# A change to a kernel

A Trainium2 kernel in raw Bass. Each change is traced through the code before it is run; then its result is given, and at the end why.

## The inputs

From the reference program:

~~~python
D_MODEL = 1024
BATCH = 1
SEQ = 256
DEPTH = 2
CTX_LEN = 256
GRID_W = 64
CONV_DIM = 512
CONV_K = 31
NA_HEADS = 8
HEAD_DIM = 64
NA_DIM = NA_HEADS * HEAD_DIM
NA_KH_MAX = 8
NA_KW = 16
ROPE_THETA = 10000.0
FFN_DIM = 2816
FFN_CONV_K = 3
N_BRANCH = 2
EPS = 1e-6
GLU_END = 2 * CONV_DIM
QKV_END = GLU_END + 3 * NA_DIM
IN_DIM = QKV_END + N_BRANCH * D_MODEL
N_META = 16
A_HEAD_DIM = 64
A_W = D_MODEL // 2
A_HEADS = A_W // A_HEAD_DIM
IDX_HEADS = 8
IDX_DIM = 64
TOPK_MAX = 256
B_HEAD_DIM = 64
B_HALF = B_HEAD_DIM // 2
B_W = D_MODEL // 4
B_HEADS = B_W // B_HEAD_DIM
C_HEAD_DIM = 64
C_W = D_MODEL // 4
C_HEADS = C_W // C_HEAD_DIM
RET_CHUNK = 128
ROPE_BASE = 10000.0
REL_BUCKETS = 32
REL_MAX_DIST = 128
D_FF = 4 * D_MODEL
Q_BLOCK = 128
IN_SIZES = (A_W, A_W, A_W, IDX_HEADS * IDX_DIM, IDX_DIM, IDX_HEADS, B_W, B_W, B_W, C_W, C_W, C_W, C_W)
IN_COLS = sum(IN_SIZES)
_first_inputs = second_inputs
_narrow_inputs = second_inputs
_drawn_inputs = setup_inputs
def setup_inputs(seed=0):
    out = dict(first_inputs(seed))
    for name, value in second_inputs(seed + 1).items():
        if name != "x":
            out[name + "_2"] = value
    return out
def setup_inputs(seed=0):
    import zlib
    import numpy as np
    out = dict(_drawn_inputs(seed))
    spreads = {}
    factors = {'na_rpb': 4.416, 'diff_lambda_2': 3.727}
    for name, (base, spread) in spreads.items():
        noise = np.random.default_rng([zlib.crc32(name.encode()), seed]).standard_normal(out[name].shape)
        drawn = base * np.exp(spread * noise) if base else spread * noise
        out[name] = jnp.asarray(drawn.astype(out[name].dtype))
    for name, factor in factors.items():
        out[name] = (out[name] * factor).astype(out[name].dtype)
    return out
~~~

## The kernel

This version passes the check below. Parts that the changes do not touch are left out, as marked.

~~~python
import math
from contextlib import ExitStack
import concourse.bass as bass
import numpy as np
from concourse import mybir
F32 = mybir.dt.float32
F32R = mybir.dt.float32r
ALU = mybir.AluOpType
ACT = mybir.ActivationFunctionType
AXX = mybir.AxisListType.X
P = 128
D = 1024
DC = D // P
SEQ = 256
CTX = 256
DEPTH = 2
# ... lines 17 to 19 left out
GRID_W = 64
# ... lines 21 to 24 left out
HD = 64
QC = HEADS * HD // P
FF_C = 2816 // P
RPB_PAD = 128
T_BOTH = SEQ + CTX
META = 16
T2 = SEQ + META
TOPK = 64
A_HEADS = 8
IDX_HEADS = 8
B_HEADS = 4
C_HEADS = 4
FF2_C = 4 * D // P
N1, N2, N0 = META + P, T2, META
S1, S2, S0 = 0, N1, N1 + N2
# ... lines 40 to 42 left out
RING = 4
# ... lines 44 to 53 left out
N_SLABS = DEPTH * (L1_SLABS + L2_SLABS)
# ... lines 55 to 66 left out
PRM2_N = _n
# ... lines 68 to 75 stand in the diff
TAB_N = _n
def lambda_init(layer):
    return 0.8 - 0.6 * math.exp(-0.3 * layer)
def build(nc, A, out, marks):
# ... lines 80 to 93 left out
    def done(name, key, by=1):
        s = sem(GROUP.get(name, name))
        counts[GROUP.get(name, name)] += by
        assert (name, key) not in seen, (name, key)
        seen[name, key] = counts[GROUP.get(name, name)]
        return s, by
    def again(name, n):
        counts[name] += n
    def after(name, key, plus=0):
        at_ = SAME.get(name, name)
        return sem(GROUP.get(at_, at_)), marks.get((name, key), 1) + plus
    with ctx:
        top = [16512]
        def at(name, shape, dt, offset):
            t = nc.alloc_sbuf_tensor_at(name, [P, *shape], dt, offset=offset)
            return t[(slice(None),) * (len(shape) + 1)]
        def sb(name, shape, dt=F32):
            n = int(np.prod(shape)) * 4
            t = at(name, shape, dt, top[0])
            top[0] += -(-n // 32) * 32
            assert top[0] <= nc.sbuf_usable_end, name
            return t
        bank = [ctx.enter_context(nc.psum_tensor(f"bank{i}", [P, 512], F32)) for i in range(8)]
        lin, aux = bank[0:4], bank[4:8]
# ... lines 118 to 124 stand in the diff
        cvec = sb("cvec", [DC, 2])
        cth = sb("cth", [DC, 2])
# ... lines 127 to 131 left out
        eps = sb("eps", [8])
        sq = sb("sq", [2, 512])
        nb_at = top[0]
        nb = sb("nb", [4, 512])
        nt, nr = nb[:, 0:2, :], nb[:, 2:4, :]
        work = top[0]
# ... lines 138 to 146 left out
        glu_t = at("glu_t", [2, 512], F32, work)
        dn_hi = at("dn_hi", [2, 512], F32R, nb_at)
# ... lines 149 to 156 stand in the diff
        h_at = top[0]
        h_hi = sb("h_hi", [DC, T_BOTH], F32R)
# ... lines 159 to 172 left out
        V = sb("V", [4, 512])
# ... lines 174 to 182 left out
        end1 = top[0]
        cos1, sin1, win = tab1[:, 0:SEQ], tab1[:, SEQ:2 * SEQ], tab1[:, 2 * SEQ:2 * SEQ + GRID_W]
        o = h_at
# ... lines 186 to 197 stand in the diff
        o = g_at
        pj = at("pj", [L2_FRONT, T2], F32, o)
        V2 = at("V2", [3, 1024], F32, o + L2_FRONT * T2 * 4)
# ... lines 201 to 204 left out
        o_lo = at("o_lo", [DC, T2], F32R, o + DC * T2 * 4)
# ... lines 206 to 215 stand in the diff
        bc_r = pj[:, QCR:QCR + 4, :]
        vec = at("vec", [VLEN], F32, cv_at)
# ... lines 218 to 227 stand in the diff
            a, b = PRM1[name]
# ... lines 229 to 233 left out
        first = {}
        n = 0
        for kind, size in (("l1", L1_SLABS), ("l2", L2_SLABS)):
# ... lines 237 to 240 left out
        def streams(ap, layer, lo=0, hi=SEQ):
# ... lines 242 to 261 left out
        def unit_steps(t, others):
            steps = []
# ... lines 264 to 271 left out
        L2_PLAN = [("slab", c) for c in range(KI, QCR)] + [("wi", 0)]
        for n, c in enumerate(range(QCR, QB)):
            L2_PLAN += [("slab", c), ("index", 2 * n), ("index", 2 * n + 1)]
        for q in range(4):
# ... lines 276 to 289 stand in the diff
            if st[0] in ("slab", "vals"):
# ... lines 291 to 296 stand in the diff
            return slice(META if layer and not key else 0, T2)
# ... lines 298 to 301 left out
        def l2_bank(step):
            at_ = L2_AT[step[0], step[1], 0] if step[0] == "vals" else L2_AT[step]
            return at_ % 4
# ... lines 305 to 313 left out
        def _(sp):
# ... lines 315 to 382 left out
            for layer in range(DEPTH):
# ... lines 384 to 393 left out
                if layer == 0:
                    up_slab = gate + 4 * DC
                    loads(up_slab + 1)
                    sp.wait_ge(*after("merged", (0, DC - 1)))
                    tb = A["tables"]
                    sp.dma_start(oneh[0:32, 0, :], tb[0:32, TAB["onehot"][0]:TAB["onehot"][1]]).then_inc(*done("vec_in", 0, 16))
                    sp.dma_start(oneh[0:12, 1, :], tb[0:12, TAB["vmask"][0]:TAB["vmask"][1]]).then_inc(*done("vec_in", 1, 16))
                    sp.dma_start(relb[0:32, :], A["rel_bias"]).then_inc(*done("vec_in", 2, 16))
# ... lines 402 to 404 left out
                else:
                    down_slab = first["l2", 0] - FF_C
                    loads(down_slab + 7)
# ... lines 408 to 429 stand in the diff
            for r in range(2):
# ... lines 431 to 433 left out
            for c in range(DC):
                sp.wait_ge(*after("out_ready", c))
                sp.dma_start(out[c * P:(c + 1) * P, :], nb[:, c % 4, 0:SEQ]).then_inc(*done(f"stored{c % 4}", c, 16))
            for c in range(DC - 4, DC):
                sp.wait_ge(*after(f"stored{c % 4}", c))
# ... lines 439 to 441 left out
        def _(pool):
            def rest(q, it=None):
                plus = 0 if it is None else it * 8
                pool.wait_ge(sem("w_hi_ready"), q + 1 + plus)
                s = q % RING
                for p in range(LO_PIECES):
# ... lines 448 to 459 stand in the diff
            def round_weights(q, it=None):
# ... lines 461 to 469 left out
                    nxt[0] += 1
# ... lines 471 to 477 stand in the diff
            act.dma_start(tab1[:, :], tb[:, TAB["cos1"][0]:TAB["win"][1]]).then_inc(*done("tab1_in", 0, 16))
            act.dma_start(prm2[:, :, :], A["prm2"]).then_inc(*done("const2_in", 0, 16))
            act.dma_start(fin_g[:, :, :], A["fin_g"]).then_inc(*done("const2_in", 1, 16))
            act.wait_ge(*after("const_in", 1))
            act.activation(cth[:, :, :], cvec[:, :, :], ACT.Tanh, scale=0.5).then_inc(*done("c_tanh", 0))
            def ada_copy(g):
                act.wait_ge(sem("ada_slab_read"), ADA_GROUP * ADA_UNIT * (g + 1))
# ... lines 485 to 492 stand in the diff
                        ahead(slab + c)
# ... lines 494 to 497 left out
                    dst = rinv[:, 0:T] if not summed and c == 0 else sq[:, c % 2, 0:T]
                    act.activation(dst, X_[:, c, 0:T], ACT.Square).then_inc(*done("norm_sq", (tag, c)))
# ... lines 500 to 709 left out
            def network2(layer):
# ... lines 711 to 715 left out
                ahead(s)
# ... lines 717 to 727 stand in the diff
                        ahead(s + L2_AT[step])
# ... lines 729 to 735 stand in the diff
                            copy(pj[:, c, cols], ps, scale=scale).then_inc(*done("p2_out", (layer, c)))
                    elif kind == "vals":
                        ahead(s + L2_AT[step])
                        if step[2] == 3:
                            for tt in range(3):
                                n = P if tt else META
# ... lines 742 to 747 stand in the diff
                            act.wait_ge(*after("index_sum", (layer, k - 2)))
                        act.activation(relu2[:, k % 2, :], aux[k % 2][:, 0:N1 + N2], ACT.Relu)\
                            .then_inc(*done("index_relu", (layer, k)))
                    elif kind == "S" and UNITS[k][0] != "c":
# ... lines 752 to 756 left out
                        for t, (lo, n) in enumerate(tiles2(layer)):
                            m = 3 * (k % 3) + t
                            act.activation(p2[:, k % 3, lo:lo + n], aux[k % 2][:, lo:lo + n], ACT.Exp,
                                           bias=small[:, m:m + 1], accum_out=small[:, 9 + m:10 + m])\
                                .then_inc(*done("exp2", (layer, k, t)))
                    elif kind == "T" and UNITS[k][0] != "c" and UNITS[k][0::2] != ("b", 0):
# ... lines 763 to 770 stand in the diff
                        r = slice((h % 2) * HD, (h % 2) * HD + HD)
                        if name == "a":
                            dst = o_hi[r, h // 2, cols2(layer)]
                        else:
                            dst = bc_raw[r, h // 2 + (2 if name == "c" else 0), cols2(layer)]
                        copy(dst, aux[3][r, cols2(layer)]).then_inc(*done("unit_out", (layer, k)))
                    elif kind == "bc_square":
                        act.wait_ge(*after("gate2", (layer, GC + 1)))
                        act.wait_ge(*after("unit_out", (layer, C_HEADS + 2 * B_HEADS - 1)))
# ... lines 780 to 788 stand in the diff
                    elif kind == "mix" and k == 0:
# ... lines 790 to 792 left out
                for c in range(DC):
# ... lines 794 to 799 left out
                    dst = ff_sum if c == 0 else sq[:, c % 2, 0:T2]
                    act.activation(dst, H[:, c, :], ACT.Square).then_inc(*done("norm_sq", (tag, c)))
# ... lines 802 to 846 left out
        def _(pe):
            readers = {}
            def claim(b):
                if b in readers:
                    pe.wait_ge(*after(*readers.pop(b)))
# ... lines 852 to 1181 left out
            def network2(layer):
# ... lines 1183 to 1189 left out
                for step in L2_PLAN:
                    kind, k = step[0:2]
                    if kind == "slab":
# ... lines 1193 to 1195 left out
                        else:
                            chunk(s + L2_AT[step], l2_bank(step), T2, u_hi, u_lo, (layer, "p2", k), reader,
                                  t0=cols2(layer, is_key(k)).start)
                        if QCR < k < QB:
                            rope2(layer, k - 1)
                    elif kind == "vals":
# ... lines 1202 to 1204 left out
                        for j in range(2):
                            kk = 2 * q + j
                            wh, wl = (w[:, i % RING, j * 512:(j + 1) * 512] for w in (w_hi, w_lo))
                            for tt in range(3):
# ... lines 1209 to 1211 left out
                                t0 = 0 if tt == 0 else META + (tt - 1) * P
                                a, al = (x[:, kk, t0:t0 + P] for x in (u_hi, u_lo))
# ... lines 1214 to 1219 left out
                        if q == 3:
                            for tt in range(3):
# ... lines 1222 to 1243 stand in the diff
                            .then_inc(*done("index_dot", (layer, k)))
                        readers[4 + k % 2] = ("index_relu", (layer, k))
# ... lines 1246 to 1248 left out
                        turn2(layer, k)
# ... lines 1250 to 1261 stand in the diff
                for m in range(RING - 1):
# ... lines 1263 to 1319 left out
            def mix2(layer, s, m, ks):
# ... lines 1321 to 1326 left out
                elif m == 0:
                    pe.wait_ge(*after("unit_lo", (layer, A_HEADS - 1)))
# ... lines 1329 to 1334 left out
            def scores2(layer, t):
                name, h, c = UNITS[t]
                r = slice((h % 2) * HD + 32 * c, (h % 2) * HD + 32 * c + (32 if name == "b" else HD))
                Q, K = {"a": (QA, KA), "b": (QB, KB), "c": (QCR, KCR)}[name]
                q, kk = pj[r, Q + h // 2, :], pj[r, K + h // 2, :]
# ... lines 1340 to 1352 stand in the diff
                o = aux[t % 2]
                pe.matmul(o[:, S1:S1 + N1], q[:, META:META + P], kk[:, 0:N1], start=True, stop=True)
                mm = pe.matmul(o[:, S2:S2 + N2], q[:, META + P:T2], kk[:, 0:N2], start=True, stop=True)
                if layer == 0:
                    mm = pe.matmul(o[:, S0:S0 + N0], q[:, 0:P], kk[:, 0:N0], start=True, stop=True)
                mm.then_inc(*done("score2", (layer, t)))
# ... lines 1359 to 1388 stand in the diff
            pe.wait_ge(*after("c_silu", 0))
            for layer in range(DEPTH):
# ... lines 1391 to 1395 left out
        def _(dve):
            def tt(o, a, b, op):
                return dve.tensor_tensor(o, a, b, op)
            def ts(o, a, s1, op0, s2=None, op1=None):
                if op1 is None:
                    return dve.tensor_scalar(o, a, s1, None, op0)
                return dve.tensor_scalar(o, a, s1, s2, op0, op1)
            def stt(o, a, s, b, op0, op1):
                return dve.scalar_tensor_tensor(out=o, in0=a, scalar=s, in1=b, op0=op0, op1=op1)
            def inverse(ap, root, name, key):
                dve.wait_ge(*after(root, key))
                dve.reciprocal(ap, ap).then_inc(*done(name, key))
                dve.wait_ge(*after(name, key))
# ... lines 1409 to 1416 left out
                def rest(c):
                    dve.wait_ge(*after("norm_hi", (tag, c)))
                    for st, cols in streams_:
                        h = hi[:, c, cols].bitcast(F32)
                        if shift is None:
                            i = tt(lo[:, c, cols], nb[:, c % 4, cols], h, ALU.subtract)
                        else:
                            i = stt(lo[:, c, cols], nb[:, c % 4, cols], shift(c, st), h, ALU.add, ALU.subtract)
                        i.then_inc(*(done("norm_lo", (tag, c)) if st == streams_[-1][0] else done("norm_lo_part", (tag, c))))
# ... lines 1426 to 1546 left out
                def rest(h):
                    r = slice((h % 2) * HD, (h % 2) * HD + HD)
                    dve.wait_ge(*after("attn_hi", (layer, h)))
                    tt(at_lo[r, h // 2, 0:T], aux[3][r, 0:T], at_hi[r, h // 2, 0:T].bitcast(F32), ALU.subtract)\
                        .then_inc(*done("attn_lo", (layer, h)))
# ... lines 1552 to 1720 left out
            def rope2(layer, c):
# ... lines 1722 to 1724 left out
                tt(aux[1][:, cols], aux[1][:, cols], sin2[:, cols], ALU.mult).then_inc(*done("rope2_part", (layer, c)))
# ... lines 1726 to 1732 left out
                tt(src, aux[1][:, cols], src, ALU.add).then_inc(*done("rope2_out", (layer, c)))
            def biased_max(layer, t):
# ... lines 1735 to 1737 left out
                if t == C_HEADS:
                    dve.wait_ge(*after("bias2_in", (layer, len(tiles2(layer)) - 1)))
# ... lines 1740 to 1750 stand in the diff
                        .then_inc(*done("max2", (layer, t, n_)))
            def probabilities(layer, t):
                name, h, comp = UNITS[t]
                if name == "c":
                    if layer == 0:
                        dve.wait_ge(*after("tab2_in", 1))
# ... lines 1757 to 1765 stand in the diff
                dve.wait_ge(*after("exp2", (layer, t, last)))
                dve.reciprocal(small[:, 18 + m:19 + m + last], small[:, 9 + m:10 + m + last]).then_inc(*done("recip2", (layer, t)))
                dve.wait_ge(*after("recip2", (layer, t)))
                if name == "b" and comp:
                    ts(small[:, 18 + m:19 + m + last], small[:, 18 + m:19 + m + last], lam[:, 5:6], ALU.mult).then_inc(*done("recip2b", (layer, t)))
                    dve.wait_ge(*after("recip2b", (layer, t)))
                for n_, (lo, n) in enumerate(tiles2(layer)):
                    pr = p2[:, t % 3, lo:lo + n]
# ... lines 1774 to 1780 left out
            def network2(layer):
# ... lines 1782 to 1801 left out
                tt(lam[:, 4:5], lam[:, 3:4], lam[:, 2:3], ALU.subtract).then_inc(*done("lam_part", (layer, 2)))
                dve.wait_ge(*after("lam_part", (layer, 2)))
                ts(lam[:, 5:6], lam[:, 4:5], lam_i, ALU.subtract).then_inc(*done("lam_part", (layer, 3)))
                a = PRM2["dnorm"][0]
# ... lines 1806 to 1813 stand in the diff
                    dve.wait_ge(*after("unit_out", (layer, t)))
                    tt(o_lo[r, h // 2, cols2(layer)], aux[3][r, cols2(layer)], o_hi[r, h // 2, cols2(layer)].bitcast(F32), ALU.subtract)\
                        .then_inc(*done("unit_lo", (layer, h)))
                for step in VECTOR_PLAN:
# ... lines 1818 to 1827 stand in the diff
                        for t, (lo, n) in enumerate(((S1, N1), (S2, N2))):
                            w = wis[:, 8 * t + h:8 * t + h + 1]
# ... lines 1830 to 1837 left out
                        if h == IDX_HEADS - 1:
                            dve.wait_ge(*after("index_sum", (layer, h)))
                            tt(score[:, :], score[:, :], causal, ALU.add).then_inc(*done("top", (layer, 0)))
                            dve.wait_ge(*after("top", (layer, 0)))
                    elif kind == "top":
# ... lines 1843 to 1850 left out
                        if r == TOPK // 8 - 1:
                            ts(nsel[:, :], score[:, :], TAKEN / 2, ALU.is_gt, NEG, ALU.mult).then_inc(*done("selected", layer))
                            dve.wait_ge(*after("selected", layer))
                    elif kind == "slab":
                        if QCR < k < QB:
                            rope2(layer, k - 1)
                        if k >= GC:
                            dve.wait_ge(*after("p2_out", (layer, k)))
# ... lines 1859 to 1865 left out
                    elif kind == "T":
# ... lines 1867 to 1878 stand in the diff
                        else:
                            i = stt(nr[:, c % 2, cols], nt[:, c % 2, cols], par2(layer, "rnorm", c - 2), pj[:, GC + c - 2, cols],
# ... lines 1881 to 1955 left out
def shape_tables():
    t = np.zeros((P, TAB_N), np.float32)
    def put(name, v):
        a, b = TAB[name]
        t[:v.shape[0], a:b] = v
# ... lines 1961 to 1971 left out
    sel = np.zeros((P, 8))
    for g in range(4):
# ... lines 1974 to 1979 stand in the diff
    ang = np.zeros((P, SEQ), f)
# ... lines 1981 to 1997 left out
    put("causal", c)
    lg = np.log1p(-np.exp2(-5.0 - np.arange(C_HEADS)))
# ... lines 2000 to 2008 stand in the diff
    bucket = np.where(n < 16, n, np.minimum(large, 31))
    put("onehot", (bucket[None, :] == np.arange(32)[:, None]) & (dist >= 0)[None, :])
# ... lines 2011 to 2015 left out
def weight_stream(w):
    slabs = []
    def tiles(m, c0):
        return m[:, c0:c0 + P].reshape(-1, P, P).transpose(1, 0, 2).reshape(P, -1)
# ... lines 2020 to 2038 left out
    for l in range(DEPTH):
        m = w["w_in_2"][l]
        at = {"qa": 0, "ka": 512, "va": 1024, "qi": 1536, "ki": 2048, "qb": 2120, "kb": 2376, "vb": 2632,
              "qc": 2888, "kc": 3144, "vc": 3400, "gc": 3656}
        def feature(names):
# ... lines 2044 to 2050 stand in the diff
        wide(m[:, at["va"]:at["va"] + 512])
# ... lines 2052 to 2061 left out
def kernel(**inputs):
# ... lines 2063 to 2078 left out
    arrays = {
# ... lines 2080 to 2086 left out
        "fin_g": np.stack([by_feature(w["final_norm_g"]), by_feature(w["final_norm_2"])], axis=1),
        "rpb": rpb,
# ... lines 2089 to 2095 stand in the diff
        nc = bacc.Bacc("TRN2", target_bir_lowering=False, num_devices=1)
# ... lines 2097 to 2105 left out
~~~

## The check

Each version is built for the chip and then run in the instruction-level simulator with its race detector on. The run must end, and the outputs must be finite and agree with the reference within bounds. A version can fail by a data race, a semaphore race, a deadlock, NaN or inf, wrong values, a read of memory that it has not written, or a refusal by the build. The simulator fills memory that was never written with NaN and refuses most reads of bytes that still belong to an earlier tile.

## Change 1, to the kernel above

~~~diff
--- before.py
+++ after.py
@@ -68,8 +68,8 @@
 TAB = {}
 _n = 0
 for _name, _w in (("ident", P), ("ones_d", P), ("ones_c", P), ("ones_h", P), ("perm1", P), ("perm2", P),
-                  ("sel", 8), ("cos1", SEQ), ("sin1", SEQ), ("win", GRID_W),
-                  ("cos2", T2), ("sin2", T2), ("causal", N1 + N2), ("decay1", 4 * 384), ("decay0", 4 * T2),
+                  ("sel", 8), ("hsel", 16), ("cos1", SEQ), ("sin1", SEQ), ("win", GRID_W),
+                  ("cos2", T2), ("sin2", T2), ("causal", N1 + N2), ("decay", 4 * 512),
                   ("onehot", VLEN), ("vmask", VLEN)):
     TAB[_name] = (_n, _n + _w)
     _n += _w
@@ -118,7 +118,7 @@
         raw = sb("raw", [RING, SLAB])
         w_hi = sb("w_hi", [RING, SLAB], F32R)
         w_lo = sb("w_lo", [RING, SLAB], F32R)
-        cst = sb("cst", [6 * P + 8])
+        cst = sb("cst", [6 * P + 24])
         prm = sb("prm", [DEPTH, PRM1_N])
         prm2 = sb("prm2", [DEPTH, PRM2_N])
         fin_g = sb("fin_g", [2, DC])
@@ -149,8 +149,7 @@
         dn_lo = at("dn_lo", [2, 512], F32R, nb_at + 4096)
         ada_part = at("ada_part", [2, 512], F32, work + 4096)
         p2 = at("p2", [3, S_ALL], F32, work)
-        pt0 = at("pt0", [2, T2], F32, work + 5184)
-        pt1 = at("pt1", [2, 384], F32, work + 7360)
+        pt = at("pt", [2, 512], F32, work + 5184)
         relu2 = at("relu2", [2, N1 + N2], F32, work + 5184)
         x_at = top[0]
         X = sb("X", [DC, T_BOTH])
@@ -186,12 +185,10 @@
         u_hi = at("u_hi", [DC, T2], F32R, o)
         u_lo = at("u_lo", [DC, T2], F32R, o + DC * T2 * 4)
         H = at("H", [DC, T2], F32, o + 2 * DC * T2 * 4)
-        decay0 = at("decay0", [4, T2], F32, o + 3 * DC * T2 * 4)
-        assert 3 * DC * T2 * 4 + 4 * T2 * 4 <= 2 * DC * T_BOTH * 4
-        tab2 = at("tab2", [2 * T2 + N1 + N2 + 4 * 384], F32, x_at)
+        tab2 = at("tab2", [2 * T2 + N1 + N2 + 4 * 512], F32, x_at)
         cos2, sin2, causal = tab2[:, 0:T2], tab2[:, T2:2 * T2], tab2[:, 2 * T2:2 * T2 + N1 + N2]
-        decay1 = tab2[:, 2 * T2 + N1 + N2:].rearrange("p (h n) -> p h n", h=4)
-        n_tab2 = 2 * T2 + N1 + N2 + 4 * 384
+        decay = tab2[:, 2 * T2 + N1 + N2:].rearrange("p (h n) -> p h n", h=4)
+        n_tab2 = 2 * T2 + N1 + N2 + 4 * 512
         score = at("score", [N1 + N2], F32, x_at + n_tab2 * 4)
         nsel = at("nsel", [N1 + N2], F32, x_at + (n_tab2 + N1 + N2) * 4)
         assert n_tab2 + 2 * (N1 + N2) <= DC * T_BOTH
@@ -206,10 +203,9 @@
         o += 2 * DC * T2 * 4
         bias2 = at("bias2", [A_HEADS + B_HEADS, S_ALL], F32, o)
         o += (A_HEADS + B_HEADS) * S_ALL * 4
-        wi_w = at("wi_w", [2, DC, 8], F32R, o)
-        wi_r = at("wi_r", [DC, 8], F32, o + 512)
-        lamp = at("lamp", [4 * 32], F32, o + 768)
-        assert o + 1280 <= end1, (o, end1)
+        wi_t = at("wi_t", [2 * P], F32, o)
+        lamp = at("lamp", [4 * 32], F32, o + 1024)
+        assert o + 1536 <= end1, (o, end1)
         assert g_at + 2 * FF2_C * T2 * 4 <= o
         KI, QI, QCR, KCR, QB, KB, QA, KA, GC = 0, 1, 5, 7, 9, 11, 13, 17, 21
         bc_raw = pj[:, QI:QI + 4, :]
@@ -218,10 +214,12 @@
         oneh = at("oneh", [2, VLEN], F32, cv_at + VLEN * 4)
         relb = at("relb", [A_HEADS + B_HEADS], F32, cv_at + 3 * VLEN * 4)
         ff_sum = nb[:, 3, 0:T2]
+        bc_inv = sq[0:8, 0, :]
         wis, lam = small[:, 32:48], small[:, 96:104]
         ident = cst[:, 0:P]
         ones_d, ones_c, ones_h = (cst[:, i * P:(i + 1) * P] for i in (1, 2, 3))
         perm1, perm2, sel = cst[:, 4 * P:5 * P], cst[:, 5 * P:6 * P], cst[:, 6 * P:6 * P + 8]
+        hsel = cst[:, 6 * P + 8:6 * P + 24]
         by_distance = nc.dram_tensor("bias_by_distance", (A_HEADS + B_HEADS, P, VLEN), F32).ap()
         by_offset = nc.dram_tensor("rpb_by_offset", (DEPTH, HEADS, 7, GRID_W, RPB_PAD), F32).ap()
         def par(layer, name, c=None, plus=0):
@@ -276,14 +274,19 @@
             L2_PLAN += [("vals", 1, q), ("top", 2 * q), ("top", 2 * q + 1)]
         L2_PLAN += [("slab", c) for c in range(QB, QA)]
         beside = [[("slab", c)] for c in range(QA, GC)] + [[("vals", 0, q)] for q in range(4)]
-        beside += [[("slab", GC)], [("slab", GC + 1)], []]
-        beside += [[("bc_square", 0)], [("bc_root", 0), ("bc_norm", 0)]]
+        beside += [[("slab", GC)], [("slab", GC + 1)]]
+        beside += [[("bc_square", 0)], [("bc_root", 0)], [("bc_spread", 0), ("bc_norm", 0)]]
         beside += [[("bc_rest", c), ("bc_norm", c + 1)] for c in range(3)]
         beside += [[("bc_rest", 3), ("mix", 0), ("mix", 1)], [("mix", 2)]]
-        VECTOR_PLAN = list(L2_PLAN)
+        VECTOR_PLAN, SCALAR_PLAN = list(L2_PLAN), list(L2_PLAN)
         for t in range(N_UNITS + 2):
             steps = unit_steps(t, beside[t])
             L2_PLAN += steps
+            mine = {k: [st for st in steps if st[0] == k] for k in "STV"}
+            if any(st[0] in ("slab", "vals") for st in beside[t]):
+                SCALAR_PLAN += mine["V"] + mine["S"] + beside[t] + mine["T"]
+            else:
+                SCALAR_PLAN += mine["V"] + beside[t] + mine["T"] + mine["S"]
             VECTOR_PLAN += [st for k in ("T", "S", "V") for st in steps if st[0] == k] + beside[t]
         L2_AT = {}
         for st in L2_PLAN:
@@ -291,6 +294,7 @@
                 L2_AT[st] = len(L2_AT)
         assert len(L2_AT) == L2_FRONT + 8
         TILES = ((S1, N1), (S2, N2), (S0, N0))
+        CHOICE_SLAB = 18
         def tiles2(layer):
             return TILES[0:2] if layer else TILES
         def cols2(layer, key=False):
@@ -408,22 +412,17 @@
                     sp.wait_ge(*after("up_kept", layer))
                     sp.wait_ge(*after("vec_out", 0))
                     sp.dma_start(H[:, :, 0:META], A["meta"]).then_inc(*done("meta_in", 0, 16))
-                    sp.dma_start(wi_r[:, :, :], A["wi"][0]).then_inc(*done("wi_in", 0, 16))
                     sp.dma_start(lamp[:, :], A["lam"][0:1, :].to_broadcast((P, P))).then_inc(*done("lam_in", 0, 16))
-                    sp.dma_start(decay0[0:16, :, :], tb[0:16, TAB["decay0"][0]:TAB["decay0"][1]]
-                                 .rearrange("p (h n) -> p h n", h=4)).then_inc(*done("tab2_in", 0, 16))
                     for r in range(3):
                         loads(down_slab + 9 + 2 * r)
                         load_bias2(0, r)
             front = first["l2", 0]
             loads(front + 7)
             sp.wait_ge(*after("fin1", DC - 1))
-            sp.dma_start(tab2[:, :], tb[:, TAB["cos2"][0]:TAB["decay1"][1]]).then_inc(*done("tab2_in", 1, 16))
+            sp.dma_start(tab2[:, :], tb[:, TAB["cos2"][0]:TAB["decay"][1]]).then_inc(*done("tab2_in", 1, 16))
             loads(front + L2_SLABS - FF2_C)
             sp.wait_ge(*after("lam_sum", (0, 1)))
             sp.dma_start(lamp[:, :], A["lam"][1:2, :].to_broadcast((P, P))).then_inc(*done("lam_in", 1, 16))
-            sp.wait_ge(*after("wi_lo", 0))
-            sp.dma_start(wi_r[:, :, :], A["wi"][1]).then_inc(*done("wi_in", 1, 16))
             front = first["l2", 1]
             loads(front + 8)
             sp.wait_ge(*after("chunk", (0, "ff2")))
@@ -448,12 +447,27 @@
                     part = slice(p * SLAB // LO_PIECES, (p + 1) * SLAB // LO_PIECES)
                     i = pool.tensor_tensor(w_lo[:, s, part], raw[:, s, part], w_hi[:, s, part].bitcast(F32), ALU.subtract)
                 i.then_inc(sem("w_lo_ready"), 1)
-            reps = N_SLABS // 8
-            with pool.Fori(0, reps) as it:
-                for b in range(8):
-                    rest(b, it)
-            for q in range(reps * 8, N_SLABS):
-                rest(q)
+            pos = [0]
+            def rests(upto):
+                reps = (upto - pos[0]) // 8
+                if reps > 1:
+                    with pool.Fori(0, reps) as it:
+                        for b in range(8):
+                            rest(pos[0] + b, it)
+                    pos[0] += reps * 8
+                while pos[0] < upto:
+                    rest(pos[0])
+                    pos[0] += 1
+            for layer in range(DEPTH):
+                rests(first["l2", layer] + CHOICE_SLAB)
+                pool.wait_ge(*after("selected", layer))
+                for r in range(2):
+                    pool.wait_ge(*after("bias2_in", (layer, r)))
+                for h in range(A_HEADS):
+                    b = bias2[:, h, 0:N1 + N2]
+                    pool.tensor_tensor(b, b, nsel[:, :], ALU.add).then_inc(*done("bias_chosen", (layer, h)))
+                    rests(first["l2", layer] + CHOICE_SLAB + h + 1)
+            rests(N_SLABS)
         @block.scalar
         def _(act):
             nxt = [0]
@@ -471,7 +485,7 @@
             def copy(dst, src, **kw):
                 return act.activation(dst, src, ACT.Copy, **kw)
             tb = A["tables"]
-            act.dma_start(cst[:, :], tb[:, TAB["ident"][0]:TAB["sel"][1]]).then_inc(*done("const_in", 0, 16))
+            act.dma_start(cst[:, :], tb[:, TAB["ident"][0]:TAB["hsel"][1]]).then_inc(*done("const_in", 0, 16))
             act.dma_start(cvec[:, :, :], A["cvec"]).then_inc(*done("const_in", 1, 16))
             act.dma_start(X[:, :, :], A["x_in"]).then_inc(*done("x_in", 0, 16))
             act.dma_start(prm[:, :, :], A["prm1"]).then_inc(*done("prm_in", 0, 16))
@@ -485,8 +499,8 @@
                 if g >= 2:
                     act.wait_ge(*after("ada_turned", g - 2))
                 copy(ada_part[:, g % 2, :], aux[2 + g % 2][:, :]).then_inc(*done("ada_part_out", g))
-            def root(dst, mean, name, key):
-                act.activation(dst, mean, ACT.Sqrt, bias=eps[:, 0:1]).then_inc(*done(name, key))
+            def root(dst, mean, name, key, m=P):
+                act.activation(dst, mean, ACT.Sqrt, bias=eps[0:m, 0:1]).then_inc(*done(name, key))
             def norm(tag, X_, T, k_ready, summed=True, slab=None):
                 for c in range(DC):
                     if slab is not None:
@@ -717,11 +731,9 @@
                 both = [(0, slice(0, T2))]
                 norm_round((layer, 3), u_hi, None, both)
                 ahead(s + 1)
-                act.wait_ge(*after("wi_in", layer))
-                copy(wi_w[:, 0, :, :], wi_r[:, :, :]).then_inc(*done("wi_hi", layer))
                 act.wait_ge(*after("lam_sum", (layer, 1)))
                 act.activation(lam[:, 2:4], lam[:, 0:2], ACT.Exp).then_inc(*done("lam_exp", layer))
-                for step in L2_PLAN:
+                for step in SCALAR_PLAN:
                     kind, k = step[0:2]
                     if kind == "slab":
                         c = k
@@ -729,7 +741,12 @@
                         act.wait_ge(*after("chunk", (layer, "p2", c)))
                         cols = cols2(layer, is_key(c))
                         ps = lin[l2_bank(step)][:, cols]
-                        if c >= GC:
+                        if c == KI:
+                            copy(wi_t[64:72, :], lin[l2_bank(step)][64:72, META:T2]).then_inc(*done("wi_out", layer))
+                            copy(pj[0:64, c, :], ps[0:64, :]).then_inc(*done("p2_out", (layer, c)))
+                            act.wait_ge(*after("p2_out", (layer, c)))
+                            act.dma_start(pj[64:128, c, :], pj[0:64, c, :]).then_inc(*done("ki_twice", layer, 16))
+                        elif c >= GC:
                             act.activation(nt[:, c % 2, cols], ps, ACT.Tanh, scale=0.5).then_inc(*done("p2_out", (layer, c)))
                         else:
                             scale = HD ** -0.5 if QA <= c < KA or KCR <= c < QB else 32 ** -0.5 if QB <= c < KB else 1.0
@@ -742,6 +759,10 @@
                                 act.wait_ge(*after("chunk", (layer, "v2", k, tt)))
                                 copy(V2[0:n, tt, k * 512:(k + 1) * 512], lin[(l2_bank(step) + tt) % 4][0:n, :])\
                                     .then_inc(*done("v2_out", (layer, k, tt)))
+                            act.wait_ge(*after("v2_out", (layer, k, 0)))
+                            for p0 in (32, 64)[0:2 - layer]:
+                                act.dma_start(V2[p0:p0 + META, 0, k * 512:(k + 1) * 512], V2[0:META, 0, k * 512:(k + 1) * 512])\
+                                    .then_inc(*done("v2_meta", (layer, k, p0), 16))
                     elif kind == "index":
                         act.wait_ge(*after("index_dot", (layer, k)))
                         if k >= 2:
@@ -763,8 +784,7 @@
                         if k >= 2 and has_values(k - 2):
                             act.wait_ge(*after("pv2", (layer, k - 2)))
                         act.wait_ge(*after("turned2", (layer, k)))
-                        copy(pt0[0:META, k % 2, cols2(layer)], aux[k % 2][0:META, cols2(layer)]).then_inc(*done("pt2", (layer, k, 0)))
-                        copy(pt1[:, k % 2, :], aux[2][:, 0:384]).then_inc(*done("pt2", (layer, k, 1)))
+                        copy(pt[:, k % 2, :], aux[2][:, :]).then_inc(*done("pt2", (layer, k)))
                     elif kind == "V" and has_values(k):
                         name, h, _ = UNITS[k]
                         act.wait_ge(*after("pv2", (layer, k)))
@@ -780,9 +800,8 @@
                         for c in range(4):
                             act.activation(nb[:, c, cols2(layer)], bc_raw[:, c, cols2(layer)], ACT.Square).then_inc(*done("bc_sq", (layer, c)))
                     elif kind == "bc_root":
-                        for c in range(4):
-                            act.wait_ge(*after("bc_summed", (layer, c)))
-                            root(bc_r[:, c, cols2(layer)], lin[c][:, cols2(layer)], "bc_root", (layer, c))
+                        act.wait_ge(*after("bc_summed", layer))
+                        root(bc_inv[:, cols2(layer)], lin[0][0:8, cols2(layer)], "bc_root", layer, 8)
                     elif kind == "bc_rest":
                         act.wait_ge(*after("bc_normed", (layer, k)))
                         copy(o_hi[:, 4 + k, cols2(layer)], nr[:, k % 2, cols2(layer)]).then_inc(*done("bc_hi", (layer, k)))
@@ -1222,22 +1241,19 @@
                                 seen["chunk", (layer, "v2", k, tt)] = seen["slab_used", i]
                                 readers[(l2_bank(step) + tt) % 4] = ("v2_out", (layer, k, tt))
                     elif kind == "wi":
-                        pe.wait_ge(*after("wi_lo", layer))
+                        pe.wait_ge(*after("wi_out", layer))
                         claim(6)
-                        for t in range(2):
-                            for kk in range(DC):
-                                t0 = META + t * P
-                                a, al = (x[:, kk, t0:t0 + P] for x in (u_hi, u_lo))
-                                o = aux[2][:, 8 * t:8 * t + 8]
-                                pe.matmul(o, a, wi_w[:, 0, kk, :], start=kk == 0, stop=False)
-                                pe.matmul(o, al, wi_w[:, 0, kk, :], start=False, stop=False)
-                                mm = pe.matmul(o, a, wi_w[:, 1, kk, :], start=False, stop=kk == DC - 1)
+                        for i in range(2):
+                            mm = pe.matmul(aux[2][:, 8 * i:8 * i + 8], wi_t[64:72, i * P:(i + 1) * P], ident[64:72, 64:72],
+                                           start=True, stop=True)
                         mm.then_inc(*done("wi_made", layer))
-                        readers[6] = ("wi_out", layer)
+                        readers[6] = ("wi_scaled", layer)
                     elif kind == "index":
                         r = slice((k % 2) * HD, (k % 2) * HD + HD)
                         claim(4 + k % 2)
                         pe.wait_ge(*after("p2_out", (layer, QI + 3)))
+                        if k == 1:
+                            pe.wait_ge(*after("ki_twice", layer))
                         q = pj[r, QI + k // 2, :]
                         pe.matmul(aux[k % 2][:, S1:S1 + N1], q[:, META:META + P], pj[r, KI, 0:N1], start=True, stop=True)
                         pe.matmul(aux[k % 2][:, S2:S2 + N2], q[:, META + P:T2], pj[r, KI, 0:N2], start=True, stop=True)\
@@ -1250,12 +1266,21 @@
                     elif kind == "V" and has_values(k):
                         values2(layer, k)
                     elif kind == "bc_root":
+                        claim(0)
                         for c in range(4):
                             pe.wait_ge(*after("bc_sq", (layer, c)))
+                            mm = pe.matmul(lin[0][0:8, cols2(layer)], hsel[:, 6 - 2 * c:14 - 2 * c], nb[:, c, cols2(layer)], start=c == 0, stop=c == 3)
+                        mm.then_inc(*done("bc_summed", layer))
+                        readers[0] = ("bc_root", layer)
+                    elif kind == "bc_spread":
+                        pe.wait_ge(*after("bc_rinv", layer))
+                        for c in range(4):
                             claim(c)
-                            pe.matmul(lin[c][:, cols2(layer)], ones_h, nb[:, c, cols2(layer)], start=True, stop=True)\
-                                .then_inc(*done("bc_summed", (layer, c)))
-                            readers[c] = ("bc_root", (layer, c))
+                            for r in range(2):
+                                mm = pe.matmul(lin[c][r * HD:(r + 1) * HD, cols2(layer)], ident[0:8, 2 * c + r:2 * c + r + 1].to_broadcast((8, HD)),
+                                               bc_inv[:, cols2(layer)], start=True, stop=True)
+                            mm.then_inc(*done("bc_spread", (layer, c)))
+                            readers[c] = ("bc_x", (layer, c))
                     elif kind == "mix":
                         mix2(layer, s + L2_FRONT + 8, k, MIX_EARLY)
                 s += L2_FRONT + 8
@@ -1340,13 +1365,15 @@
                 if name == "c":
                     pe.wait_ge(*after("rope2_out", (layer, QB - 1)))
                     claim(4 + t % 2)
-                    pe.matmul(aux[t % 2][0:META, cols2(layer)], kk[:, 0:META], q[:, cols2(layer)], start=True, stop=True)
-                    claim(6)
-                    pe.matmul(aux[2][:, 0:256], kk[:, META:META + P], q[:, META:T2], start=True, stop=True)
-                    pe.matmul(aux[2][:, 256:384], kk[:, META + P:T2], q[:, META + P:T2], start=True, stop=True)\
+                    o = aux[t % 2]
+                    pe.matmul(o[:, 0:2 * P], kk[:, META:META + P], q[:, META:T2], start=True, stop=True)
+                    pe.matmul(o[:, 2 * P:3 * P], kk[:, META + P:T2], q[:, META + P:T2], start=True, stop=True)
+                    if layer == 0:
+                        pe.matmul(o[64:64 + META, 3 * P:3 * P + META], kk[:, 0:META], q[:, 0:META], start=True, stop=True)
+                    pe.matmul(o[0:META, 3 * P:4 * P], kk[:, 0:META], q[:, META:META + P], start=True, stop=True)
+                    pe.matmul(o[32:32 + META, 3 * P:4 * P], kk[:, 0:META], q[:, META + P:T2], start=True, stop=True)\
                         .then_inc(*done("score2", (layer, t)))
-                    readers[4 + t % 2] = ("pt2c", (layer, t, 0))
-                    readers[6] = ("pt2c", (layer, t, 1))
+                    readers[4 + t % 2] = ("pt2c", (layer, t))
                     return
                 pe.wait_ge(*after("p2_out", (layer, K + (3 if name == "a" else 1))))
                 claim(4 + t % 2)
@@ -1359,30 +1386,33 @@
                 readers[4 + t % 2] = ("exp2", (layer, t, len(tiles2(layer)) - 1))
             def turn2(layer, t):
                 pe.wait_ge(*after("prob2", (layer, t)))
-                claim(4 + t % 2)
-                pr = p2[:, t % 3, :]
-                o0 = aux[t % 2][0:META, :]
-                if layer == 0:
-                    pe.matmul(o0[:, 0:META], pr[0:META, S0:S0 + META], ident[0:META, 0:META], start=True, stop=True)
-                pe.matmul(o0[:, META:META + P], pr[:, S1:S1 + META], ident, start=True, stop=True)
-                pe.matmul(o0[:, META + P:T2], pr[:, S2:S2 + META], ident, start=True, stop=True)
                 claim(6)
-                pe.transpose(aux[2][:, 0:P], pr[:, S1 + META:S1 + META + P], ident)
-                pe.transpose(aux[2][:, P:2 * P], pr[:, S2 + META:S2 + META + P], ident)
-                pe.transpose(aux[2][:, 2 * P:3 * P], pr[:, S2 + META + P:S2 + T2], ident)\
+                pr, o = p2[:, t % 3, :], aux[2]
+                pe.transpose(o[:, 0:P], pr[:, S1 + META:S1 + META + P], ident)
+                pe.transpose(o[:, P:2 * P], pr[:, S2 + META:S2 + META + P], ident)
+                pe.transpose(o[:, 2 * P:3 * P], pr[:, S2 + META + P:S2 + T2], ident)
+                if layer == 0:
+                    pe.matmul(o[64:64 + META, 3 * P:3 * P + META], pr[0:META, S0:S0 + META], ident[0:META, 0:META], start=True, stop=True)
+                pe.matmul(o[0:META, 3 * P:4 * P], pr[:, S1:S1 + META], ident, start=True, stop=True)
+                pe.matmul(o[32:32 + META, 3 * P:4 * P], pr[:, S2:S2 + META], ident, start=True, stop=True)\
                     .then_inc(*done("turned2", (layer, t)))
-                readers[4 + t % 2] = ("pt2", (layer, t, 0))
-                readers[6] = ("pt2", (layer, t, 1))
+                readers[6] = ("pt2", (layer, t))
             def values2(layer, t):
                 name, h, _ = UNITS[t]
                 r = slice((h % 2) * HD, (h % 2) * HD + HD)
                 col = {"a": 0, "b": 512, "c": 768}[name] + h * HD
                 claim(7)
-                pe.wait_ge(*after("pt2c" if name == "c" else "pt2", (layer, t, 1)))
+                pe.wait_ge(*after("pt2c" if name == "c" else "pt2", (layer, t)))
                 pe.wait_ge(*after("v2_out", (layer, 0 if name == "a" else 1, 2)))
-                pe.matmul(aux[3][r, cols2(layer)], V2[0:META, 0, col:col + HD], pt0[0:META, t % 2, cols2(layer)], start=True, stop=False)
-                pe.matmul(aux[3][r, META:T2], V2[:, 1, col:col + HD], pt1[:, t % 2, 0:256], start=False, stop=False)
-                pe.matmul(aux[3][r, META + P:T2], V2[:, 2, col:col + HD], pt1[:, t % 2, 256:384], start=False, stop=True)\
+                if t in (0, C_HEADS + 2 * B_HEADS):
+                    pe.wait_ge(*after("v2_meta", (layer, 0 if name == "a" else 1, 32 if layer else 64)))
+                o, pr = aux[3][r, :], pt[:, t % 2, :]
+                if layer == 0:
+                    pe.matmul(o[:, 0:META], V2[64:64 + META, 0, col:col + HD], pr[64:64 + META, 3 * P:3 * P + META], start=True, stop=True)
+                pe.matmul(o[:, META:T2], V2[:, 1, col:col + HD], pr[:, 0:2 * P], start=True, stop=False)
+                pe.matmul(o[:, META:META + P], V2[0:META, 0, col:col + HD], pr[0:META, 3 * P:4 * P], start=False, stop=False)
+                pe.matmul(o[:, META + P:T2], V2[:, 2, col:col + HD], pr[:, 2 * P:3 * P], start=False, stop=False)
+                pe.matmul(o[:, META + P:T2], V2[32:32 + META, 0, col:col + HD], pr[32:32 + META, 3 * P:4 * P], start=False, stop=True)\
                     .then_inc(*done("pv2", (layer, t)))
                 readers[7] = ("unit_lo", (layer, h)) if name == "a" else ("unit_out", (layer, t))
             pe.wait_ge(*after("const_in", 1))
@@ -1740,11 +1770,10 @@
                 dve.wait_ge(*after("score2", (layer, t)))
                 n_all = sum(n for _, n in tiles2(layer))
                 s = aux[t % 2][:, 0:n_all]
+                if name == "a":
+                    dve.wait_ge(*after("bias_chosen", (layer, h)))
                 tt(s, s, bias2[:, h if name == "a" else A_HEADS + h, 0:n_all], ALU.add).then_inc(*done("biased2", (layer, t)))
                 dve.wait_ge(*after("biased2", (layer, t)))
-                if name == "a":
-                    tt(s[:, 0:N1 + N2], s[:, 0:N1 + N2], nsel[:, :], ALU.add).then_inc(*done("chosen2", (layer, t)))
-                    dve.wait_ge(*after("chosen2", (layer, t)))
                 for n_, (lo, n) in enumerate(tiles2(layer)):
                     m = 3 * (t % 3) + n_
                     dve.tensor_reduce(small[:, m:m + 1], aux[t % 2][:, lo:lo + n], AXX, ALU.max, negate=True)\
@@ -1757,9 +1786,7 @@
                     dve.wait_ge(*after("score2", (layer, t)))
                     if t >= 2:
                         dve.wait_ge(*after("pv2", (layer, t - 2)))
-                    tt(pt0[0:META, t % 2, cols2(layer)], aux[t % 2][0:META, cols2(layer)], decay0[0:META, h, cols2(layer)], ALU.mult)\
-                        .then_inc(*done("pt2c", (layer, t, 0)))
-                    tt(pt1[:, t % 2, :], aux[2][:, 0:384], decay1[:, h, :], ALU.mult).then_inc(*done("pt2c", (layer, t, 1)))
+                    tt(pt[:, t % 2, :], aux[t % 2][:, :], decay[:, h, :], ALU.mult).then_inc(*done("pt2c", (layer, t)))
                     return
                 m = 3 * (t % 3)
                 last = len(tiles2(layer)) - 1
@@ -1806,8 +1833,6 @@
                 ts(prm2[:, layer, a:a + 1], prm2[:, layer, a:a + 1], 1.0 - lam_i, ALU.mult).then_inc(*done("lam_part", (layer, 4)))
                 a = PRM2["rnorm"][0]
                 ts(prm2[:, layer, a:a + 2], prm2[:, layer, a:a + 2], 0.5, ALU.mult).then_inc(*done("lam_part", (layer, 5)))
-                dve.wait_ge(*after("wi_hi", layer))
-                tt(wi_w[:, 1, :, :], wi_r[:, :, :], wi_w[:, 0, :, :].bitcast(F32), ALU.subtract).then_inc(*done("wi_lo", layer))
                 def unit_rest(t):
                     h = UNITS[t][1]
                     r = slice((h % 2) * HD, (h % 2) * HD + HD)
@@ -1818,10 +1843,10 @@
                     kind, k = step[0:2]
                     if kind == "wi":
                         dve.wait_ge(*after("wi_made", layer))
-                        ts(wis, aux[2][:, 0:16], IDX_HEADS ** -0.5 * 64 ** -0.5, ALU.mult).then_inc(*done("wi_out", layer))
+                        ts(wis, aux[2][:, 0:16], IDX_HEADS ** -0.5 * 64 ** -0.5, ALU.mult).then_inc(*done("wi_scaled", layer))
                         if layer == 0:
                             dve.wait_ge(*after("tab2_in", 1))
-                        dve.wait_ge(*after("wi_out", layer))
+                        dve.wait_ge(*after("wi_scaled", layer))
                     elif kind == "index":
                         h = k
                         dve.wait_ge(*after("index_relu", (layer, h)))
@@ -1867,12 +1892,13 @@
                         probabilities(layer, k)
                     elif kind == "V" and UNITS[k][0] == "a":
                         unit_rest(k)
+                    elif kind == "bc_root":
+                        inverse(bc_inv[:, cols2(layer)], "bc_root", "bc_rinv", layer)
                     elif kind == "bc_norm":
                         c = k
-                        dve.wait_ge(*after("bc_root", (layer, 3)))
                         cols = cols2(layer)
-                        inverse(bc_r[:, c, cols], "bc_root", "bc_rinv", (layer, c))
-                        tt(nt[:, c % 2, cols], bc_raw[:, c, cols], bc_r[:, c, cols], ALU.mult).then_inc(*done("bc_x", (layer, c)))
+                        dve.wait_ge(*after("bc_spread", (layer, c)))
+                        tt(nt[:, c % 2, cols], bc_raw[:, c, cols], lin[c][:, cols], ALU.mult).then_inc(*done("bc_x", (layer, c)))
                         dve.wait_ge(*after("bc_x", (layer, c)))
                         if c < 2:
                             i = ts(nr[:, c % 2, cols], nt[:, c % 2, cols], par2(layer, "dnorm", 0), ALU.mult)
@@ -1974,6 +2000,9 @@
         for s in range(2):
             sel[32 * g + s, 2 * g + s] = 1
     put("sel", sel)
+    hsel = np.zeros((P, 16))
+    hsel[i, 6 + i // HD] = 1 / HD
+    put("hsel", hsel)
     f = np.float32
     pos = np.arange(SEQ)
     inv = (f(10000.0) ** (-np.arange(0, 32, 2, dtype=f) / f(32))).astype(f)
@@ -2000,9 +2029,14 @@
     def decay(keys, queries):
         d = queries[None, None, :] - keys[:, None, None]
         return np.where(d >= 0, np.exp(lg[None, :, None] * np.maximum(d, 0)), 0.0)
-    d1 = np.concatenate([decay(META + i, np.arange(META, T2)), decay(META + P + i, np.arange(META + P, T2))], axis=2)
-    put("decay1", d1.reshape(P, -1))
-    put("decay0", decay(np.arange(META), np.arange(T2)).reshape(META, -1))
+    q1, q2 = np.arange(META, META + P), np.arange(META + P, T2)
+    d = np.zeros((P, C_HEADS, 512))
+    d[:, :, 0:P], d[:, :, P:2 * P] = decay(META + i, q1), decay(META + i, q2)
+    d[:, :, 2 * P:3 * P] = decay(META + P + i, q2)
+    m = np.arange(META)
+    d[0:META, :, 3 * P:4 * P], d[32:32 + META, :, 3 * P:4 * P] = decay(m, q1), decay(m, q2)
+    d[64:64 + META, :, 3 * P:3 * P + META] = decay(m, m)
+    put("decay", d.reshape(P, -1))
     dist = T2 - 1 - np.arange(VLEN)
     n = np.maximum(dist, 0)
     large = 16 + (np.log(np.maximum(n, 1).astype(f) / f(16)) / f(math.log(8)) * f(16)).astype(np.int32)
@@ -2044,7 +2078,7 @@
             for name, n in names:
                 for c in range(n):
                     slabs.append(tiles(m, at[name] + c * P))
-        slabs.append(tiles(np.concatenate([m[:, 2048:2112]] * 2, axis=1), 0))
+        slabs.append(tiles(np.concatenate([m[:, 2048:2120], np.zeros_like(m[:, 0:56])], axis=1), 0))
         feature([("qi", 4), ("qc", 2), ("kc", 2)])
         wide(np.concatenate([m[:, at["vb"]:at["vb"] + 256], m[:, at["vc"]:at["vc"] + 256]], axis=1))
         feature([("qb", 2), ("kb", 2), ("qa", 4), ("ka", 4)])
@@ -2089,7 +2123,6 @@
         "meta": by_feature(w["meta_2"]).transpose(0, 2, 1),
         "rel_bias": w["rel_bias_2"],
         "lam": w["diff_lambda_2"].reshape(DEPTH, P),
-        "wi": w["w_in_2"][:, :, 2112:2120].reshape(DEPTH, DC, P, 8).transpose(0, 2, 1, 3),
     }
     arrays = {k: np.ascontiguousarray(v) for k, v in arrays.items()}
     def emit(marks):
~~~

### Trace

1. Inventory, in diff order.
- Tables: `hsel` is added and `decay` (4*512) replaces `decay1`/`decay0`. `cst` grows by 64 bytes.
- `pt` [2,512] at work+5184 replaces `pt0`/`pt1`. `tab2` grows.
- `wi_t` replaces `wi_w`/`wi_r`, and `lamp` moves to o+1024. `bc_inv` lives in `sq[0:8,0]`.
- Plans: a separate `SCALAR_PLAN`, new `bc_spread`, `CHOICE_SLAB = 18`.
- SP: the `wi_in` and `decay0` loads go.
- Pool: `rests`, with waits on `selected` and `bias2_in`, and adds of `nsel` into `bias2`.
- ACT: the KI copy plus DMA `ki_twice`, DMAs `v2_meta`, one `pt` copy, an 8-row root.
- PE: wi transposes, `bc_summed`, `bc_spread`, packed scores, turns and values at partitions 0, 32 and 64.
- DVE: wait `bias_chosen`, one decay product, `bc_rinv`.
- Host: `hsel` and `decay` fills, the KI slab with 72 columns, `wi` removed.

2. Space. `tab2` is 544+416+2048 = 3008 words. With two 416-word tiles that makes 3840, under 8*512 = 4096. `p2` is 3*432*4 = 5184 bytes, so `pt` starts at its end and reaches 9280, below the old end at 10432. The total for `end1` needs left-out lines and cannot be formed; the growth is 256 bytes.

3. Is wi right? The slab takes columns 2048:2120, so rows 64..71 of the bank hold the eight weights. ACT copies `[64:72, META:T2]`, 256 columns, into `wi_t`. PE waits `wi_out`, then multiplies `wi_t[64:72, ...]` by `ident[64:72, 64:72]`, both starting at 64, giving [128,8] at columns 0 and 8. The reader of bank 6 is `wi_scaled`, which DVE signals. The lin bank's reader is the KI copy issued after the wi copy on ACT's FIFO queue. This holds.

4. Who fills `pj[64:128, KI]`? ACT waits `p2_out` for KI, then issues the DMA of rows 0..63. Index k=0 reads rows 0..63; k=1 is the first odd one and waits `ki_twice`. Later odd heads follow on PE.

5. `v2_meta` counts. Layer 0, k=1: 16 and 32; k=0: 48 and 64. Unit 0 waits key 64, count 32. Could k=0's DMAs add to that count? They are issued at t=11, after ACT has waited for `pv2` of unit 0, which PE produces after that wait. Unit 12 waits 64. In layer 1 only p0=32 exists: 80, then 96, again with the last key waited. Every wait names the last DMA outstanding on that semaphore.

6. Packed matmuls. For c units, columns 0:256, 256:384 and 384:512 match the fill of `d`. Rows 0, 32 and 64 of the last block match `V2[0:16]`, `V2[32:48]`, `V2[64:80]`, and both operands of each value matmul start at the same partition. In bank 7 the layer-0 `0:META` group is complete before `META:T2` with start=True clears the bits, and both later start=False ranges lie inside that output. A K=128 matmul separates the row tiles 0 and 32.

7. Whole-bank reads. `copy(pt..., aux[2][:, :])` reads rows of columns 384:512 that the turn does not write. Bank 6 was read whole by `ada_copy`, so it is written earlier. For banks 4 and 5 the earlier writes of columns 416:512 sit in left-out lines. The unused rows of `pt` are never matmul operands.

8. bc norm. `hsel` slice 6-2c:14-2c puts 1/64 in its columns 2c and 2c+1: c=0 gives 0,1 and c=3 gives 6,7. `bc_inv` is rooted by ACT, inverted by DVE, and PE waits `bc_rinv`. The spread writes rows 0:64 from 2c and 64:128 from 2c+1. DVE waits `bc_spread`, and bank c is released by `bc_x`. `beside` has 8+4+2+3+3+2 = 22 entries for 22 trips.

9. Deadlock through Pool? `selected` comes after `top` 7, behind slab 12 (5+4+4 slabs). Pool serves slabs 0..17 before waiting for it. ACT and SP are at most a ring of four beyond, so nothing before `selected` needs slab 18. Between heads Pool waits only on `w_hi_ready`. The loop offset is a multiple of 8, so `q % RING` is kept. ACT's V-first order waits on PE work whose `pt2` and `exp2` came from earlier trips. No cycle appears in the printed lines.

10. Bytes of `bias2` and `nsel`. Pool waits `selected` before reading `nsel`; DVE waits `bias_chosen` for each head before reading. Layer 1's rewrite of `nsel` follows all eight of layer 0. Pool touches heads 0..7 only.

11. Which increments can meet Pool's wait on `bias2_in`? `for r in range(2): pool.wait_ge(*after("bias2_in", (layer, r)))`. `done` and `after` pick the semaphore by name alone, so every r shares one. SP calls `load_bias2(0, r)` for r = 0, 1, 2. The body is left out; with one 16-step DMA per key the marks are 16, 32, 48. DVE waits only the last key, `len(tiles2(layer)) - 1`. Pool now waits 16, then 32, with the third DMA possibly unfinished.

12. Does something close that? Between the calls stand `loads(down_slab + 9 + 2 * r)`, which bear on the slab ring and show no wait on `bias2_in`. `selected` descends from index scores and tables, none of which read `bias2`; the only earlier reader's wait, at `t == C_HEADS`, comes later on DVE. The Trainium skill's DMA page says completion is not FIFO per issuing engine, and that two DMAs in flight on one semaphore let the later one's engine completions fill the earlier one's count. So, if these DMAs were still in flight at Pool's waits, 16 could be met by parts of r=0 and r=1, and 32 by parts of r=1 and r=2. In layer 1 the first wait has the same form, with r=1 as the later DMA. A wait inside the unseen `load_bias2` could order them.

13. Weighing. Operands, shapes, values and slot order close. The remaining fault is the intermediate wait on a semaphore shared by bias DMAs that nothing printed orders, met first in layer 0 on Pool. Timing would leave the values right, since these loads are issued long before, so a race report is likelier than wrong numbers. The forecast is a semaphore race, with doubt from the unseen helper.

Verdict before the run: it fails with a semaphore race (chance of passing: 45 in 100).

### Result

The version failed with a data race.

~~~text
PsumBankConflict: PSUM bank conflict (core 0): PE WRITE(bank7) and the earlier PE WRITE(bank7) both use PSUM bank 7, partitions 0-31, and nothing orders them: the earlier instruction is PE instruction #6785 and engine PE is only synchronized with PE instructions through #6784. PSUM collision: two Tensor Engine matmuls from different row tiles (stationary operands at SBUF partitions 64 and 0, tiling mode 32x64) write the same PSUM bank quadrant (partitions 0-63 and 0-63) without ordering. The PE array runs different row tiles of one tiling mode concurrently; on trn2 this is NRT error 1004 (PSUM_COLLISION) at 4 or more fp32 columns per matmul and silently wrong sums at 1-2 columns.
Prior Instruction I-10599 :  PE Matmult wait:S[v2_meta]>=32 out=[dt.float32@bank7_set:[[512, 64], [1, 16]]] in=[dt.float32@pt_79_set+65920:[[1024, 16], [1, 16]], dt.float32@V2_110_set+197376:[[3072, 16], [1, 64]]] start_tensor_calc=True stop_tensor_calc=True tile_size=(32, 64) tile_position=(64, 0) 
Current Instruction I-10601 :  PE Matmult out=[dt.float32@bank7_set+16:[[512, 64], [1, 128]]] in=[dt.float32@pt_79_set+384:[[1024, 16], [1, 128]], dt.float32@V2_110_set+768:[[3072, 16], [1, 64]]] start_tensor_calc=False stop_tensor_calc=False tile_size=(32, 64) tile_position=(0, 0) 
~~~

## Trying a fix

The message names two PE writes of bank 7, partitions 0-63: the prior one, I-10599, has its stationary operand at partition 64, the current one, I-10601, at 0, both with tile_size (32, 64). They are the new V2[64:64 + META] and V2[0:META] products of values2. Only the K=128 product over V2[:, 1] stands between them, and queue order past it completes nothing: PE is synchronized through #6784, while the prior write is #6785. Disjoint columns do not help, since the bank and quadrant are the same. The next pair, V2[0:META] and V2[32:32 + META], has the same slip, in both layers. Within one tiling mode, bank and quadrant, each change of row tile needs a completed predecessor. Increments of pv2 at the first two META products, each awaited by PE, supply it and keep the packed layout; separate banks would need another free bank and an extra addition. Within one step of scores2, turn2, wi or bc_spread, the 32- or 64-row products of one bank share their row start.

~~~diff
--- before.py
+++ after.py
@@ -1409,8 +1409,13 @@
                 o, pr = aux[3][r, :], pt[:, t % 2, :]
                 if layer == 0:
-                    pe.matmul(o[:, 0:META], V2[64:64 + META, 0, col:col + HD], pr[64:64 + META, 3 * P:3 * P + META], start=True, stop=True)
+                    pe.matmul(o[:, 0:META], V2[64:64 + META, 0, col:col + HD], pr[64:64 + META, 3 * P:3 * P + META], start=True, stop=True)\
+                        .then_inc(*done("pv2", (layer, t, 0)))
                 pe.matmul(o[:, META:T2], V2[:, 1, col:col + HD], pr[:, 0:2 * P], start=True, stop=False)
-                pe.matmul(o[:, META:META + P], V2[0:META, 0, col:col + HD], pr[0:META, 3 * P:4 * P], start=False, stop=False)
+                if layer == 0:
+                    pe.wait_ge(*after("pv2", (layer, t, 0)))
+                pe.matmul(o[:, META:META + P], V2[0:META, 0, col:col + HD], pr[0:META, 3 * P:4 * P], start=False, stop=False)\
+                    .then_inc(*done("pv2", (layer, t, 1)))
                 pe.matmul(o[:, META + P:T2], V2[:, 2, col:col + HD], pr[:, 2 * P:3 * P], start=False, stop=False)
+                pe.wait_ge(*after("pv2", (layer, t, 1)))
                 pe.matmul(o[:, META + P:T2], V2[32:32 + META, 0, col:col + HD], pr[32:32 + META, 3 * P:4 * P], start=False, stop=True)\
                     .then_inc(*done("pv2", (layer, t)))
~~~

Row tile 64 completes before row tile 0 starts, and row tile 0 before row tile 32, so no two of them can meet in bank 7. PE waits only on its own earlier products, so no cycle arises. No semaphore is added; the marks of pv2 are recounted, and readers keep waiting for the last increment of a unit. A left-out line that counts pv2 by hand would break. The intermediate bias2_in waits of Pool remain the main doubt, with later packed reads behind them. Chance of passing: 74 in 100.

The patched version passed the check.

The pass confirms that increments of `pv2`, awaited by PE, order row tiles 64, 0 and 32 in bank 7; the patched version was not run on a chip. The reported fault is gone and the packing is kept. The message names only tiles 64 and 0; the pair 0 and 32 was mended by the same reading of the code, and no run shows its wait alone. In layer 1 only the first of the two META products has an added increment. Beyond one step, "share their row start" does not hold: bank 6 takes `wi_t[64:72, ...]` in `wi` and `pr[0:META, ...]` in `turn2`. There `claim(6)` supplies the order. The check reported no other place.

## Why change 1 failed

The Trainium skill's PSUM page gives the rule: row tiles of one tiling mode may not write one bank and quadrant at once, and software must order them. Before the change, `values2` had one narrow product per unit, at partition 0, so no pair existed within a unit, and `claim(7)` orders one unit after another.

For the chip the case is unclear: that page records error 1004, while the TensorE page says matmuls start and end in program order. That order alone does not keep row tiles apart, since the same page has them run concurrently. These runs do not show what a full-array matmul in between does on the chip.

The trace in hindsight. Step 6 went wrong: "A K=128 matmul separates the row tiles 0 and 32." Position in the queue was taken as ordering between row tiles, with no wait in the code behind it. The step also never tested tile 64 against tile 0, the reported pair. It checked that both operands of each matmul share a start partition, but did not list the start partitions per bank and look for a `pe.wait_ge` between them.

Steps 11 to 13 ranked the intermediate `bias2_in` waits first. Step 13 was wrong to call them "The remaining fault", because the unordered row tiles in bank 7 were still there, and its forecast of a semaphore race missed the data race. The patched version leaves them alone and passed, so the checker did not object to them. The body of `load_bias2` is not printed, and the pass settles nothing about the chip.

To carry over. When a change packs small-K matmuls at different SBUF start partitions into one PSUM bank and quadrant, list each matmul's row tile. Where two of one tiling mode differ, require that the earlier has completed before the later starts, by a wait on it, by a chain of waits such as `claim` or by an explicit drain. A K=128 matmul between them did not count as that wait here.
